# A change to a kernel

A Trainium2 kernel in raw Bass. Each change is traced through the code before it is run; then its result is given, and at the end why.

## The inputs

From the reference program:

~~~python
D_MODEL = 1024
BATCH = 1
SEQ = 1024
DEPTH = 1
D_POOL = D_MODEL
POOL_WINDOWS = (2, 4, 8, 16)
POOL_GROUPS = len(POOL_WINDOWS)
POOL_GROUP_WIDTH = D_POOL // POOL_GROUPS
D_SSM = D_MODEL
SSM_GROUP = 16
SSM_GROUPS = D_SSM // SSM_GROUP
SSM_STATE = 64
DT_MIN = 1e-3
DT_MAX = 1e-1
RMS_EPS = 1e-6
IN_SPLITS = (D_POOL, 2 * D_POOL, 2 * D_POOL + D_SSM, 2 * D_POOL + 2 * D_SSM,
             2 * D_POOL + 2 * D_SSM + D_MODEL)
IN_COLS = 2 * D_POOL + 2 * D_SSM + 2 * D_MODEL
kernel_name = 'hybrid_pool_s5_gated_block'
_drawn_inputs = setup_inputs
def setup_inputs(seed: int = 0) -> dict:
    key = jax.random.key(seed)
    ks = jax.random.split(key, 24)
    f32 = jnp.float32
    def nrm(k, shape, s):
        return jax.random.normal(k, shape, f32) * s
    G, P, H = SSM_GROUPS, SSM_STATE, SSM_GROUP
    n_idx = jnp.arange(P, dtype=f32)
    return {
        'x': nrm(ks[0], (BATCH, SEQ, D_MODEL), 1.0),
        'c': nrm(ks[1], (BATCH, D_MODEL), 1.0),
        'w_ada': nrm(ks[2], (DEPTH, D_MODEL, 3 * D_MODEL), 0.5 * D_MODEL ** -0.5),
        'b_ada': nrm(ks[3], (DEPTH, 3 * D_MODEL), 0.02),
        'norm_pre': 1.0 + nrm(ks[4], (DEPTH, D_MODEL), 0.02),
        'norm_post': 1.0 + nrm(ks[5], (DEPTH, D_MODEL), 0.02),
        'w_in': nrm(ks[6], (DEPTH, D_MODEL, IN_COLS), D_MODEL ** -0.5),
        'pool_w': nrm(ks[7], (DEPTH, POOL_GROUPS, POOL_GROUP_WIDTH, POOL_GROUP_WIDTH),
                      POOL_GROUP_WIDTH ** -0.5),
        'pool_scale': 1.0 + nrm(ks[8], (DEPTH, D_POOL), 0.02),
        'ssm_a_re': -0.5 + nrm(ks[9], (DEPTH, G, P), 0.01),
        'ssm_a_im': math.pi * n_idx + nrm(ks[10], (DEPTH, G, P), 0.01),
        'ssm_log_dt': jax.random.uniform(ks[11], (DEPTH, G), f32,
                                         math.log(DT_MIN), math.log(DT_MAX)),
        'ssm_b_re': nrm(ks[12], (DEPTH, G, P, H), (2 * H) ** -0.5),
        'ssm_b_im': nrm(ks[13], (DEPTH, G, P, H), (2 * H) ** -0.5),
        'ssm_c_re': nrm(ks[14], (DEPTH, G, H, P), P ** -0.5),
        'ssm_c_im': nrm(ks[15], (DEPTH, G, H, P), P ** -0.5),
        'ssm_d': nrm(ks[16], (DEPTH, G, H), 0.5),
        'glu_w': nrm(ks[17], (DEPTH, D_SSM, D_SSM), D_SSM ** -0.5),
        'glu_b': nrm(ks[18], (DEPTH, D_SSM), 0.02),
        'w_branch_pool': nrm(ks[19], (DEPTH, D_POOL, D_MODEL), D_POOL ** -0.5),
        'w_branch_ssm': nrm(ks[20], (DEPTH, D_SSM, D_MODEL), D_SSM ** -0.5),
        'w_out': nrm(ks[21], (DEPTH, D_MODEL, D_MODEL), D_MODEL ** -0.5),
    }
def setup_inputs(seed=0):
    import zlib
    import numpy as np
    out = dict(_drawn_inputs(seed))
    spreads = {}
    factors = {'norm_pre': 6.655,
     'norm_post': 22.46,
     'pool_scale': 25.821,
     'ssm_a_re': 64.0,
     'ssm_a_im': 43.256,
     'ssm_log_dt': 50.68,
     'ssm_b_re': 61.04,
     'ssm_b_im': 61.2,
     'ssm_c_re': 59.496,
     'ssm_c_im': 61.12,
     'glu_w': 6.216,
     'glu_b': 64.0}
    for name, (base, spread) in spreads.items():
        noise = np.random.default_rng([zlib.crc32(name.encode()), seed]).standard_normal(out[name].shape)
        drawn = base * np.exp(spread * noise) if base else spread * noise
        out[name] = __import__('jax').numpy.asarray(drawn.astype(out[name].dtype))
    for name, factor in factors.items():
        out[name] = (out[name] * factor).astype(out[name].dtype)
    return out
~~~

## The kernel

This version passes the check below. Parts that the changes do not touch are left out, as marked.

~~~python
from contextlib import ExitStack
import concourse.bass as bass
from concourse import mybir
from concourse.alu_op_type import AluOpType as ALU
ACT = mybir.ActivationFunctionType
F32 = mybir.dt.float32
F32R = mybir.dt.float32r
I32 = mybir.dt.int32
P = 128
D = 1024
KT = D // P
SEQ = 1024
CH = 8
NC = SEQ // CH
HALF = 512
G = 64
SG = 16
# ... lines 18 to 22 left out
EPS = 1e-6
# ... lines 24 to 47 left out
for a in range(0, KT, 2):
    USES += [("gl", a), ("gl", a + 1), ("ga", a), ("ga", a + 1)]
USES += [("bs", n) for n in range(KT)]
JOBS += [("gl", n) for n in range(KT)] + [("bs", n) for n in range(KT)]
# ... lines 52 to 57 stand in the diff
P1, P2, P6, P5, P3, P4, P7 = range(7)
S_ORDER = [(j, i) for j in range(NP) for i in (P1, P2, P6, P5, P7, P4, P3)]
S_POS = {u: n for n, u in enumerate(S_ORDER)}
RING, BANKS = 8, 5
# ... lines 62 to 71 left out
def previous(p):
    if p == 4:
        return JOB[USES[0]]
    q = p - 2
    while q >= 0 and USES[q][0] == "ga":
        q -= 2
    return None if q < 0 else JOB[USES[q]]
def half_pi_parts():
    unit = 10 ** 35
    rest, parts = 157079632679489661923132169163975144, []
    rest <<= 34
    for bits in (10, 22, 34):
        n = rest // (unit << (34 - bits))
        parts.append(n / 2 ** bits)
        rest -= n * (unit << (34 - bits))
    return parts + [rest / (unit << 34)]
class Steps:
    def __init__(self, eng, sem):
        self.eng, self.sem, self.k = eng, sem, 0
# ... lines 91 to 95 left out
    def do(self, ins):
        self.did(ins)
        self.landed()
def build(nc, x, c_d, cols_d, consts_d, a_re_d, a_im_d, log_dt_d, bc_d, w_ada_d, wstream_d, pool_d, w_out_d, out):
    ctx = ExitStack()
    with ctx:
        def sem(name):
            return ctx.enter_context(nc.semaphore(name))
        def psum(name):
            return ctx.enter_context(nc.psum_tensor(name, [P, 2 * HALF], F32))
# ... lines 106 to 121 left out
        ada = at("ada", b_shape, bop_at)
# ... lines 123 to 130 left out
        gt = [new(f"gt{s}", [P, SEQ]) for s in range(2)]
        mod_out = at("mod_out", [P, 2, D], gt_at)
        rt_at = cur[0]
        rt = [new(f"rt{s}", [P, SEQ]) for s in range(2)]
# ... lines 135 to 140 left out
        def halves(ap):
            return ap.rearrange("p (f m) -> p f m", f=2)
# ... lines 143 to 146 left out
        x_tok = at("x_tok", big, b_at)
# ... lines 148 to 217 left out
        mod_acc = new("mod_acc", [P, 2 * KT])
        g_col = new("g_col", [P, KT])
# ... lines 220 to 223 left out
        stat = new("stat", [P, 6, 8])
        ones = at("ones", [P, P], cur[0])
        pw_raw = new("pw_raw", [P, 4, P])
        gate_row = at("gate_row", [P, D], cur[0])
        silu_row = at("silu_row", [P, D], cur[0])
        zs_t = [gt[1], at("zs_t", [P, SEQ], cur[0])]
# ... lines 230 to 232 left out
        npre, b_ada = cols[:, 0:8], cols[:, 8:32]
        npost, pscale, glu_b = cols[:, 32:40], cols[:, 40:48], cols[:, 48:56]
        ident = consts[:, 0:128]
# ... lines 236 to 239 left out
        ps = [psum("ps0"), psum("ps1"), psa]
        psb = psum("psb")
        banks = [psb[:, HALF:D], ps[1][:, 0:HALF], ps[0][:, 0:HALF], ps[0][:, HALF:D], ps[1][:, HALF:D]]
# ... lines 243 to 246 left out
        b12_d = scratch("b12_d", [4, P, HALF])
# ... lines 248 to 261 left out
            return [sem(name + "0"), sem(name + "1")]
        small_in = sem("small_in")
        ada_in = [sem(f"ada_in{q}") for q in range(KT)]
        tile_in = [sem(f"tile_in{n}") for n in range(KT)]
# ... lines 266 to 271 stand in the diff
        x_sums, x_var, x_root, x_scaled = sem("x_sums"), sem("x_var"), sem("x_root"), sem("x_scaled")
        h_ready, h_done = sem("h_ready"), sem("h_done")
        b12_stored, b12_in, b12_hi, b12_lo = (sem("b12_stored"), sem("b12_in"), sem("b12_hi"),
                                              sem("b12_lo"))
# ... lines 276 to 304 left out
        gate_taken, diag_ready, row_done, row_ready = (sem("gate_taken"), sem("diag_ready"),
                                                       sem("row_done"), sem("row_ready"))
        reload_in = two("reload_in")
# ... lines 308 to 311 left out
        o_sums, o_var, o_root, o_ready = sem("o_sums"), sem("o_var"), sem("o_root"), sem("o_ready")
        out_stored = two("out_stored")
# ... lines 314 to 316 left out
        def slot(u):
            return SLOT[JOB[u]]
        def evicted(u):
            return SLOT[:JOB[u] + 1].count(slot(u))
        x_view = x.rearrange("o (c t) d -> (o t) c d", t=CH)
        o_view = out.rearrange("o (c t) d -> (o t) c d", t=CH)
        def newton(steps, cols_, factor):
            tt, stt, ts = nc.vector.tensor_tensor, nc.vector.scalar_tensor_tensor, nc.vector.tensor_scalar
            var, root, r, t = stat[:, 1, cols_], stat[:, 2, cols_], stat[:, 3, cols_], stat[:, 4, cols_]
            steps.do(nc.vector.reciprocal(r, root))
            steps.do(tt(t, r, r, ALU.mult))
            steps.do(stt(t, t, -0.5, var, ALU.mult, ALU.mult))
            steps.do(stt(t, t, 1.5, r, ALU.add, ALU.mult))
            if factor != 1.0:
                steps.do(ts(t, t, factor, None, ALU.mult))
# ... lines 332 to 362 left out
        def s5_steps(eng, steps):
            do, tt, ts = steps.do, eng.tensor_tensor, eng.tensor_scalar
# ... lines 365 to 381 left out
        def exp(steps, out_, in_, width):
            do = steps.do
            tt, stt, ts = nc.vector.tensor_tensor, nc.vector.scalar_tensor_tensor, nc.vector.tensor_scalar
# ... lines 385 to 397 left out
        def plain_angles(steps):
            do, tt, ts = steps.do, nc.vector.tensor_tensor, nc.vector.tensor_scalar
# ... lines 400 to 402 left out
        def magnitudes(steps):
            do, tt, ts = steps.do, nc.vector.tensor_tensor, nc.vector.tensor_scalar
# ... lines 405 to 409 left out
        def reduced_angles(steps):
            do, stt = steps.do, nc.vector.scalar_tensor_tensor
            k, r, q = (wide[m] for m in ("k", "r", "q"))
            src = wide["ang"]
            for scale in (2048.0, 1.0):
                rounded(steps, k, src, 1.0 / (1.5707963267948966 * scale))
                for part in half_pi_parts():
                    do(stt(r, k, -part * scale, src, ALU.mult, ALU.add))
                    src = r
            rounded(steps, q, k, 0.25)
            do(stt(q, q, -4.0, k, ALU.mult, ALU.add))
        def sine(steps):
            do = steps.do
            tt, stt, ts = nc.vector.tensor_tensor, nc.vector.scalar_tensor_tensor, nc.vector.tensor_scalar
            r, p, z = (wide[m] for m in ("r", "p", "z"))
            do(tt(z, r, r, ALU.mult))
            do(ts(p, z, 1 / 362880, -1 / 5040, ALU.mult, ALU.add))
            do(tt(p, p, z, ALU.mult))
            do(stt(p, p, 1 / 120, z, ALU.add, ALU.mult))
            do(stt(p, p, -1 / 6, z, ALU.add, ALU.mult))
            do(stt(wide["sn"], p, 1.0, r, ALU.add, ALU.mult))
        def cos_sin(steps):
            do = steps.do
            tt, stt, ts = nc.vector.tensor_tensor, nc.vector.scalar_tensor_tensor, nc.vector.tensor_scalar
# ... lines 434 to 451 left out
        def factors(steps):
            do, tt, ts = steps.do, nc.vector.tensor_tensor, nc.vector.tensor_scalar
# ... lines 454 to 464 left out
            do(ts(num, pr[:, :, 7], -1.0, None, ALU.add))
# ... lines 466 to 478 left out
        def powers(steps, *spans):
            do, tt, ts, cmul, square = s5_steps(nc.vector, steps)
# ... lines 481 to 487 left out
        def in_out_coefficients(steps):
            do, tt, ts, cmul, _ = s5_steps(nc.vector, steps)
# ... lines 490 to 493 left out
            do(ts(coef[:, :, 8:16], coef[:, :, 8:16], sign, -1.0, ALU.mult, ALU.mult))
            do(ts(coef[:, :, 16:24], pr[:, :, 0:8], sign, None, ALU.mult))
            ts(coef[:, :, 24:32], pi[:, :, 0:8], -1.0, None, ALU.mult).then_inc(coef_ready, 1)
        def rotations(steps):
            do, tt, ts, cmul, square = s5_steps(nc.gpsimd, steps)
# ... lines 499 to 503 left out
            for at_re, at_im, first, levels in ((48, 64, 0, 4), (32, 40, 4, 3)):
                do(nc.gpsimd.memset(coef[:, :, at_re:at_re + 1], 1.0))
                do(nc.gpsimd.memset(coef[:, :, at_im:at_im + 1], 0.0))
                for l in range(levels):
                    n = 1 << l
                    er = e_re[:, first + l, :].unsqueeze(2).broadcast_to((P, G, n))
                    ei = e_im[:, first + l, :].unsqueeze(2).broadcast_to((P, G, n))
# ... lines 511 to 521 stand in the diff
                if p >= 2:
                    sp.wait_ge(raw_free[p % 2], p // 2)
                sp.dma_start(raw[p % 2][:, :, :], wstream_d[HOST.index(USES[p])]).then_inc(raw_in[p % 2], 16)
            def pair_read(j):
                sp.wait_ge(pair_sum, 4 * j + 4)
                sp.wait_ge(pair_lo, 7 * j + P4 + 1)
            def load_pair(j):
                if j == 0:
                    sp.wait_ge(coef_stored, 16)
                elif j == 1:
# ... lines 532 to 538 left out
            def store_gs(n):
                sp.wait_ge(job_out[slot(("gs", n))], evicted(("gs", n)))
                sp.dma_start(gs_d[n], gt[n % 2][:, :]).then_inc(gs_stored[n % 2], 16)
            sp.dma_start(cols[:, :], cols_d).then_inc(small_in, 16)
            sp.dma_start(consts[:, :], consts_d).then_inc(small_in, 16)
            sp.dma_start(silu_row[:, :], c_d).then_inc(c_in, 16)
            sp.dma_start(par["are"], a_re_d).then_inc(small_in, 16)
            sp.dma_start(par["aim"], a_im_d).then_inc(small_in, 16)
# ... lines 547 to 555 stand in the diff
            load_w(2)
            load_w(3)
            sp.wait_ge(h_done, KT)
            for k in range(4):
                sp.dma_start(b12_d[k], h_full[k][:, HALF:SEQ]).then_inc(b12_stored, 16)
            for n in range(4):
                load_w(n + 4)
                store_gs(n)
            load_w(8)
# ... lines 565 to 572 left out
            def load_cfp(e):
                for q in range(2):
                    half_p = slice(NS * q, NS * q + NS)
                    sp.dma_start((cfp if e == 0 else cfp_a)[half_p, :, :], coef_d[2 * e + q][half_p, :].rearrange("p (g f) -> p g f", f=CF)[:, :, IO:CF]).then_inc(cfp_in, 16)
            def made(chunk):
# ... lines 578 to 581 left out
                elif kind == "sin":
# ... lines 583 to 586 left out
                elif kind == "in":
# ... lines 588 to 597 left out
            def store_pair(j):
# ... lines 599 to 603 left out
                sp.dma_start(pair_d[kind][a], gt[j % 2][:, :]).then_inc(pair_stored[j % 2], 16)
                sp.dma_start(pair_d[kind][a + 1], rt[j % 2][:, :]).then_inc(pair_stored[j % 2], 16)
# ... lines 606 to 612 left out
            sp.wait_ge(job_out[slot(("zs", 0))], evicted(("zs", 0)))
            sp.dma_start(zs_d[0], gt[0][:, :]).then_inc(zs_stored, 16)
# ... lines 615 to 674 left out
            for m in range(KT):
                i, p, last = m // 2, USE["up", m], m == KT - 1
# ... lines 677 to 700 left out
            def load_yp(n):
                sp.wait_ge(yp_stored[n % 2], 16 * (n // 2) + 16)
                sp.dma_start(yp_in[n], yp_d[n]).then_inc(tile_in[n], 16)
# ... lines 704 to 708 left out
            sp.wait_ge(job_out[slot(("zs", 7))], evicted(("zs", 7)))
            sp.dma_start(zs_d[7], pu[:, PAD:]).then_inc(zs_stored, 16)
            sp.wait_ge(mm_done, JOB["pp", 7] + 1)
            def load_gp(n):
                sp.dma_start(gt[0][:, :], gp_d[n]).then_inc(gp_in, 16)
# ... lines 714 to 718 left out
            sp.wait_ge(job_out[slot(("pp", 7))], evicted(("pp", 7)))
            load_gp(0)
            load_w(p + 3)
# ... lines 722 to 728 left out
            for n in range(KT):
                load_w(p + n + 4)
# ... lines 731 to 735 left out
                sp.wait_ge(job_out[slot(("bp", n))], evicted(("bp", n)))
                sp.dma_start(m1_d[n], rt[n % 2][:, :]).then_inc(m1_stored[n % 2], 16)
                if n + 1 < KT:
                    load_gp(n + 1)
            for n in range(2):
                sp.wait_ge(m1_stored[n], 16 * 4)
                sp.dma_start(rt[n][:, :], m1_d[n]).then_inc(reload_in[n], 16)
            sp.wait_ge(yz_done, KT)
            sp.dma_start(silu_row[:, :], c_d).then_inc(c_in, 16)
            for p in range(USE["bp", 0] + KT + 4, USE["bs", 3]):
                load_w(p)
            for n in range(2):
                sp.wait_ge(gs_stored[n], 16 * 4)
                sp.wait_ge(gated, KT - 1 + n)
                sp.dma_start(gt[n][:, :], gs_d[n]).then_inc(g_in[n], 16)
            for n in range(KT):
                sp.wait_ge(in_lo_done, 2 * KT + n + 1)
                sp.dma_start(wo_raw[:, n, :], w_out_d[n * P:n * P + P, :]).then_inc(tile_in[n], 16)
            for n in range(KT):
                if n + 3 < KT:
                    load_w(USE["bs", n + 3])
                sp.wait_ge(m_lo_done, n + 1)
                if n + 2 < KT:
                    sp.dma_start(rt[n % 2][:, :], m1_d[n + 2]).then_inc(reload_in[n % 2], 16)
                    sp.dma_start(gt[n % 2][:, :], gs_d[n + 2]).then_inc(g_in[n % 2], 16)
            for t in range(CH):
# ... lines 762 to 774 stand in the diff
        @block.scalar
        def _(act):
# ... lines 777 to 807 stand in the diff
                act.wait_ge(mm_done, JOB[u] + 1)
                src = ps[slot(u)][:, :]
                if len(dst.shape) == 3:
                    src = src.rearrange("p (t c) -> p t c", c=NC)
                fn(dst, src, func, **kw).then_inc(job_out[slot(u)], 1)
            def t_high(k):
                act.wait_ge(b12_stored, 16 * 4)
                act.wait_ge(t_made, 4 * k + 4)
                fn(t_hi[:, k, :, :], t_f[:, k, :, :], ACT.Copy).then_inc(t_hi_done, 1)
            for n in range(KT):
                if n >= 2:
                    act.wait_ge(gs_stored[n % 2], 16 * (n // 2))
                evac(("gs", n), gt[n % 2][:, :], ACT.Tanh, scale=0.5)
                if n == 0:
                    continue
                if n + 2 < len(FIRST):
                    split_hi(n + 2)
                if n == 5:
                    t_high(0)
                elif n == 6:
# ... lines 828 to 831 left out
            def pair_high(j, i):
                o = 7 * j + i
                s = from_sum(i)
                if s is None:
# ... lines 836 to 840 left out
                elif o >= 4:
                    act.wait_ge(mm_done, JOB[FIRST[-1 if o < 6 else -2]] + 1)
                u = pair_raw[j % 2]
                src = {P1: u[:, 0, 0:4, :], P2: u[:, 0, 4:8, :], P4: u[:, 1, 4:8, :]}.get(i)
                if src is None:
                    src = r_f[o % RING // 4][:, o % 4, :].rearrange("p (k m) -> p k m", m=P)
                fn(r_hi[o % RING // 4][:, o % 4, :].rearrange("p (k m) -> p k m", m=P), src, ACT.Copy).then_inc(pair_hi, 1)
            def copy_p1(j):
# ... lines 849 to 854 left out
                fn(gt[j % 2][:, 0:HALF], banks[S_POS[j, P1] % BANKS], ACT.Copy).then_inc(copied, 1)
            def prep_out(chunk):
                if chunk is None or chunk[0] != "in":
# ... lines 858 to 862 left out
                fn(win_new[:, :, :].rearrange("p g q -> p (g q)"), psa[:, :], ACT.Copy).then_inc(win_ready, 1)
                act.wait_ge(a_done, b + 1)
                act.wait_ge(k_stored, 16 * CH * b)
                fn(ks[:, :, :].rearrange("p g h -> p (g h)"), psb[:, 0:P], ACT.Copy).then_inc(k_taken, 1)
# ... lines 867 to 875 left out
            for j in range(NP):
# ... lines 877 to 890 left out
                else:
                    act.wait_ge(b12_in, 16 * 4)
                    fn(bop[:, 1, 0, :, :], b12[:, :, :], ACT.Copy).then_inc(b12_hi, 1)
# ... lines 894 to 897 left out
                if kind != "us":
                    func, scale = (ACT.Tanh, 0.5) if kind == "gp" else (ACT.Silu, 1.0)
                    act.wait_ge(added, 7 * j + 6)
                    fn(rt[j % 2][:, :], rt[j % 2][:, :], func, scale=scale).then_inc(func_done, 1)
# ... lines 902 to 933 left out
            for m in range(KT):
# ... lines 935 to 944 left out
                if m % 2 == 0:
                    act.wait_ge(pw_in, 16 * i + 16)
                    if i:
                        act.wait_ge(mm_done, JOB["pp", m - 1] + 1)
                    fn(pw_hi[:, :, :], pw_raw[:, :, :], ACT.Copy).then_inc(pw_hi_done, 1)
                if m:
                    store_y(m - 1)
                if m >= 2:
                    act.wait_ge(job_out[slot(("pp", m - 2))], evicted(("pp", m - 2)))
# ... lines 954 to 957 left out
            def in_high(n):
                if n < FROM_TILE:
                    act.wait_ge(tile_in[n], 32)
                    src = yp_in[n]
                else:
                    act.wait_ge(job_out[slot(("pp", n))], evicted(("pp", n)))
                    src = rt[n % 2][:, :]
                fn(hb(0, n), halves(src), ACT.Copy).then_inc(in_hi_done, 1)
# ... lines 966 to 974 left out
            split_hi(USE[following[1]])
            act.wait_ge(y_loaded, 16 * KT)
            for n in range(KT):
                fn(y_hi[:, n, :], y_raw[:, n, :], ACT.Copy).then_inc(in_hi_done, 1)
            for u in following[2:]:
                split_hi(USE[u])
            act.wait_ge(c_in, 32)
            fn(silu_row[:, :], silu_row[:, :], ACT.Silu).then_inc(silu_ready, 1)
            for n in range(KT):
                act.wait_ge(yz_done, KT)
                act.wait_ge(job_out[slot(("bp", 7))], evicted(("bp", 7)))
                if n >= 2:
                    act.wait_ge(gated, n - 1)
                evac(("gl", n), gt[n % 2][:, :], ACT.Tanh, scale=0.5, bias=glub[:, n:n + 1])
                split_hi(USE[("gl", n + 2) if n + 2 < KT else ("bs", n + 2 - KT)])
                act.wait_ge(gated, n + 1)
                fn(hb(0, n), halves(y_raw[:, n, :]), ACT.Copy).then_inc(in_hi_done, 1)
            def m_high(n):
                act.wait_ge(m_sum, n + 1)
                fn(m_hi[:, n, :], rt[n % 2][:, :], ACT.Copy).then_inc(m_hi_done, 1)
            def wo_high(n):
                act.wait_ge(tile_in[n], 16 * 3 if n < FROM_TILE else 16 * 2)
                fn(wo_hi[n], wo_raw[:, n, :], ACT.Copy).then_inc(in_hi_done, 1)
            for n in range(KT - 1):
                if n < KT - 2:
                    split_hi(USE["bs", n] + 2)
                m_high(n)
                if n == 4:
                    act.wait_ge(row_done, 1)
                    fn(gate_row[:, :], psa[:, :], ACT.Copy).then_inc(row_ready, 1)
# ... lines 1005 to 1007 left out
            act.wait_ge(mm_done, JOB["bs", 7] + 1)
# ... lines 1009 to 1013 left out
            for t in range(CH):
                if t:
                    act.wait_ge(o_sums, t)
                if t < CH - 1:
                    act.wait_ge(mm_done, JOB["out", t] + 1)
                    fn(squares[:, :], ps[slot(("out", t))][:, :], ACT.Square, accum_out=stat[:, 0, t:t + 1]).then_inc(o_sums, 1)
                else:
                    for f in range(2):
                        act.wait_ge(mm_done, JOB["out", t] + 1 + f)
                        fn(squares[:, f * HALF:f * HALF + HALF], ps[slot(("out", t))][:, f * HALF:f * HALF + HALF], ACT.Square,
# ... lines 1024 to 1029 stand in the diff
            ts = nc.vector.tensor_scalar
            steps = Steps(dve, dve_step)
            do, did = steps.do, steps.did
            def split_lo(p):
                dve.wait_ge(hi_done, SPLIT[USES[p]] + 1)
                hi, lo = (wx_hi, wx_lo) if p == 2 else (w_hi[p % 2], w_lo[p % 2])
                tt(lo[:, :, :], raw[p % 2][:, :, :], hi[:, :, :].bitcast(F32), ALU.subtract).then_inc(raw_free[p % 2], 1)
            def row_sum(scratch_, row, acc):
# ... lines 1038 to 1076 stand in the diff
            dve.wait_ge(angle_ready, 1)
            factors(steps)
            split_lo(4)
            complex_factor(steps)
            powers(steps, (6, 7, 7, 1), (4, 6, 6, 2))
            split_lo(5)
            powers(steps, (0, 4, 4, 4))
            split_lo(6)
            in_out_coefficients(steps)
            def t_sums(k):
                b11, b12 = h_full[k][:, 0:HALF], h_full[k][:, HALF:SEQ]
                b21, b22 = h_full[k + 4][:, 0:HALF], h_full[k + 4][:, HALF:SEQ]
# ... lines 1089 to 1098 left out
            dve.wait_ge(mm_done, JOB[USES[2]] + 1)
# ... lines 1100 to 1102 left out
            split_lo(7)
# ... lines 1104 to 1108 left out
            split_lo(8)
# ... lines 1110 to 1318 left out
            def yp_out(n):
                dve.wait_ge(mm_done, JOB["pp", n] + 1)
                if n >= 2:
                    dve.wait_ge(yp_stored[n % 2], 16 * (n // 2))
                stt(rt[n % 2][:, :], ps[slot(("pp", n))][:, :], pscale[:, n:n + 1], gt[n % 2][:, :],
                    ALU.mult, ALU.mult).then_inc(job_out[slot(("pp", n))], 1)
# ... lines 1325 to 1346 left out
            def in_low(n):
                dve.wait_ge(in_hi_done, n + 1)
                src = yp_in[n] if n < FROM_TILE else rt[n % 2][:, :]
                tt(hb(1, n), halves(src), hb(0, n).bitcast(F32), ALU.subtract).then_inc(in_lo_done, 1)
# ... lines 1351 to 1355 left out
            def m1_out(n):
                dve.wait_ge(gp_in, 16 * n + 16)
                dve.wait_ge(mm_done, JOB["bp", n] + 1)
                if n >= 2:
                    dve.wait_ge(m1_stored[n % 2], 16 * (n // 2))
                stt(rt[n % 2][:, :], gt[0][:, :], 1.0, ps[slot(("bp", n))][:, :], ALU.add, ALU.mult).then_inc(job_out[slot(("bp", n))], 1)
            def gate_sum(n):
# ... lines 1363 to 1366 left out
                stt(psa[:, :], raw[p % 2][:, :, :].rearrange("p k m -> p (k m)"), 1.0, silu_row[:, :], ALU.mult, ALU.mult,
                    accum_out=mod_acc[:, n % 2:n % 2 + 1]).then_inc(raw_free[p % 2], 1)
                dve.wait_ge(raw_free[p % 2], p // 2 + 1)
                stt(gate_col[:, n:n + 1], mod_acc[:, n % 2:n % 2 + 1], b_ada[:, n + 16:n + 17],
# ... lines 1371 to 1374 left out
            def yz(n):
                dve.wait_ge(zs_in[n % 2], 16 * (n // 2) + 16)
                dve.wait_ge(in_lo_done, KT + n + 1)
                stt(y_raw[:, n, :], zs_t[n % 2][:, :], 0.5, y_raw[:, n, :], ALU.mult, ALU.mult).then_inc(yz_done, 1)
            for n in range(KT):
                split_lo(USE[("bp", n + 1) if n + 1 < KT else ("gl", 0)])
# ... lines 1381 to 1387 left out
            split_lo(USE["gl", 1])
            dve.wait_ge(yz_done, KT)
            for n in range(KT):
                if n == 0:
                    dve.wait_ge(silu_ready, 2)
                gate_sum(n)
                dve.wait_ge(job_out[slot(("gl", n))], evicted(("gl", n)))
                stt(y_raw[:, n, :], gt[n % 2][:, :], 1.0, y_raw[:, n, :], ALU.add, ALU.mult).then_inc(gated, 1)
                split_lo(USE[("gl", n + 2) if n + 2 < KT else ("bs", n + 2 - KT)])
                dve.wait_ge(in_hi_done, 2 * KT + n + 1)
# ... lines 1398 to 1404 stand in the diff
                dve.wait_ge(in_hi_done, 3 * KT + n + 1)
                tt(wo_lo[:, n, :], wo_raw[:, n, :], wo_hi[n].bitcast(F32), ALU.subtract).then_inc(in_lo_done, 1)
            def merge(n):
                q, last = n % 2, n == KT - 1
                if last:
# ... lines 1410 to 1412 left out
                dve.wait_ge(mm_done, JOB["bs", n] + 1)
                stt(gt[q][:, :], gt[q][:, :], 1.0, ps[slot(("bs", n))][:, :], ALU.add, ALU.mult).then_inc(job_out[slot(("bs", n))], 1)
                dve.wait_ge(job_out[slot(("bs", n))], evicted(("bs", n)))
                dve.wait_ge(reload_in[q], 16 * (n // 2) + 16)
                tt(rt[q][:, :], gt[q][:, :], rt[q][:, :], ALU.add).then_inc(m_sum, 1)
                if last:
# ... lines 1419 to 1421 left out
                tt(m_lo[:, n, :], rt[q][:, :], m_hi[:, n, :].bitcast(F32), ALU.subtract).then_inc(m_lo_done, 1)
            for n in range(KT):
                if n < KT - 2:
                    split_lo(USE["bs", n] + 2)
                merge(n)
            for n in range(5, KT):
                wo_low(n)
            dve.wait_ge(row_ready, 1)
# ... lines 1430 to 1451 stand in the diff
            h = tuple(lambda k, f, q=q: bop[:, 2 * (k // 4) + f, q, k % 4, :] for q in range(2))
            def plain(hi, lo):
                return tuple(lambda k, f, x=x: x[:, k, f * HALF:f * HALF + HALF] for x in (hi, lo))
            def k_step(u, k, x_hi, x_lo):
                p = USE[u]
                hi, lo = (wx_hi, wx_lo) if p == 2 else (w_hi[p % 2], w_lo[p % 2])
                for q, (a, b) in enumerate(((hi, x_hi), (hi, x_lo), (lo, x_hi))):
                    for f in range(2):
                        last = mm(ps[slot(u)][:, f * HALF:f * HALF + HALF], a[:, k, :], b(k, f),
                                  start=k == 0 and q == 0, stop=k == KT - 1 and q == 2)
                return last
            def begin(u):
                pe.wait_ge(raw_free[USE[u] % 2], USE[u] // 2 + 1)
                if evicted(u) > 1:
                    pe.wait_ge(job_out[slot(u)], evicted(u) - 1)
            def product(u, xs, split=None):
                begin(u)
                for k in range(KT):
                    if split is not None:
                        pe.wait_ge(in_lo_done, split + k + 1)
                    last = k_step(u, k, *xs)
                last.then_inc(mm_done, 1)
            def x_transposed(k):
# ... lines 1475 to 1484 stand in the diff
            begin(("gs", 1))
            for k in range(KT):
                if k + 2 < KT:
                    x_transposed(k + 2)
                pe.wait_ge(h_done, k + 1)
                for n in range(2):
                    last = k_step(("gs", n), k, *h)
                    if k == KT - 1:
                        last.then_inc(mm_done, 1)
            for u in FIRST[2:]:
                product(u, h)
            def part_a(chunk):
                if chunk is None or chunk[0] != "in":
# ... lines 1498 to 1501 left out
                for g in range(GB):
                    vg = v[:, g, :, :].rearrange("p j h -> p (j h)")
                    last = nc.tensor.transpose(psa[:, g * P:g * P + P], vg, ident)
                last.then_inc(turned, 1)
                pe.wait_ge(k_taken, b)
                for g in range(GB):
                    vg = v[:, g, :, :].rearrange("p j h -> p (j h)")
                    last = mm(psb[:, g * SG:g * SG + SG], vg, cc[:, g, :], start=True, stop=True)
                last.then_inc(a_done, 1)
# ... lines 1511 to 1515 left out
            def half_product(j, i):
# ... lines 1517 to 1521 left out
                elif n in (1, 2):
                    s = 2 - n
                    pe.wait_ge(job_out[s], SLOT[:len(FIRST)].count(s))
                bank = banks[n % BANKS]
                wide_b = {P1: 0, P2: 2, P3: 3}.get(i)
                for k in range(4):
                    if wide_b is None:
# ... lines 1529 to 1532 left out
                    w = slice(k * P, k * P + P)
                    a_hi, a_lo = r_hi[o % RING // 4][:, o % 4, w], r_lo[o % RING // 4][:, o % 4, w]
                    for q, (a, b) in enumerate(((a_hi, b_hi), (a_hi, b_lo), (a_lo, b_hi))):
                        last = mm(bank, a, b, start=k == 0 and q == 0, stop=k == 3 and q == 2)
                last.then_inc(st_done, 1)
# ... lines 1538 to 1548 left out
            def part_b(m):
# ... lines 1550 to 1552 left out
                for g in range(GB):
                    last = mm(psa[:, g * P:g * P + P], win[:, g, :], u_in[m % 2][:, g, :], start=True, stop=True)
                last.then_inc(x_done, 1)
            def part_c(m):
# ... lines 1557 to 1562 left out
                for g in range(GB):
                    mm(psb[:, g * P:g * P + P], taps[:, g, :, :].rearrange("p r h -> p (r h)"), u_in[m % 2][:, g, :],
                       start=True, stop=False)
                    last = mm(psb[:, g * P:g * P + P], wout[:, g, :, :].rearrange("p r h -> p (r h)"), sq[:, g, :],
                              start=False, stop=True)
                last.then_inc(y_done, 1)
            def pool_product(n):
                u = ("pp", n)
                q = n % 2
                pe.wait_ge(job_out[slot(u)], evicted(u) - 1)
                for k in range(2):
                    for p, (a, b) in enumerate(((pw_hi, pool_hi), (pw_hi, pool_lo), (pw_lo, pool_hi))):
                        for f in range(2):
                            last = mm(ps[slot(u)][:, f * HALF:f * HALF + HALF], a[:, 2 * q + k, :],
# ... lines 1577 to 1613 left out
            for n in range(KT):
                product(("bs", n), h, 2 * KT if n == 0 else None)
                if n == 3:
                    pe.wait_ge(diag_ready, KT + 1)
                    for f in range(2):
                        last = mm(psa[:, f * HALF:f * HALF + HALF], ones[:, :], gate_row[:, f * HALF:f * HALF + HALF],
# ... lines 1620 to 1641 left out
def kernel(x, c, w_ada, b_ada, norm_pre, norm_post, w_in, pool_w, pool_scale,
# ... lines 1643 to 1649 left out
    def tiles(w):
        w = np.asarray(w)
        return w.reshape(w.shape[0] // P, P, w.shape[1] // P, P).transpose(2, 1, 0, 3)
    ada = np.asarray(w_ada[0]).T.reshape(3 * KT, P, D)
# ... lines 1654 to 1705 left out
~~~

## The check

Each version is built for the chip and then run in the instruction-level simulator with its race detector on. The run must end, and the outputs must be finite and agree with the reference within bounds. A version can fail by a data race, a semaphore race, a deadlock, NaN or inf, wrong values, a read of memory that it has not written, or a refusal by the build. The simulator fills memory that was never written with NaN and refuses most reads of bytes that still belong to an earlier tile. The race detector takes semaphore waits and drains, with what follows from them, as order. Queue order serves between TensorE's matmuls and transposes, except in the row-tile case below; on another engine it does not order a compute instruction's write after an earlier compute instruction's read, whatever the distance. It also counts as data races, when nothing orders them, two engines on one PSUM bank and 32-partition quadrant, reads included; two matmuls from different row tiles of one tiling mode into one bank and quadrant; and two Pool instructions in which different Q7 cores both read or both write the same 16 partitions, the cores being counted from each operand's start partition. A wait on an engine's compute instruction covers its earlier compute instructions. Most reads of SBUF or PSUM bytes last written under another tensor's name are refused, padding included.

## Change 1, to the kernel above

~~~diff
--- before.py
+++ after.py
@@ -52,6 +52,7 @@
 JOBS += [("out", t) for t in range(KT)]
 USE = {u: p for p, u in enumerate(USES)}
 JOB = {u: j for j, u in enumerate(JOBS)}
+X_TILES_ACT, X_TILES_DVE = ((0, 1, 2, 3), (5, 7)), ((), (4, 6))
 SLOT = [j if j < 3 else (j - 1) % 2 for j in range(len(JOBS))]
 SPLIT = {u: s for s, u in enumerate([u for u in USES if u[0] != "ga"])}
 FROM_TILE = 6
@@ -266,6 +267,7 @@
         raw_in, raw_free = two("raw_in"), two("raw_free")
         hi_done, mm_done = sem("hi_done"), sem("mm_done")
         job_out = two("job_out") + [sem("job_out2")]
+        v_sums, shifted, shift_done = sem("v_sums"), sem("shifted"), sem("shift_done")
         c_in, silu_ready, mod_ready = sem("c_in"), sem("silu_ready"), sem("mod_ready")
         mod_acc_done = sem("mod_acc_done")
         xt_done, h_hi_done = sem("xt_done"), sem("h_hi_done")
@@ -511,11 +513,9 @@
                     cmul(coef[:, :, at_re + n:at_re + 2 * n], coef[:, :, at_im + n:at_im + 2 * n],
                          coef[:, :, at_re:at_re + n], coef[:, :, at_im:at_im + n], er, ei,
                          tmp_c[:, :, 0:n], tmp_d[:, :, 0:n])
-        def store_out(sp, t):
-            parts = [slice(0, HALF), slice(HALF, D)] if t == CH - 1 else [slice(0, D)]
-            for n, part in enumerate(parts):
-                sp.wait_ge(o_ready, t + 1 + n)
-                sp.dma_start(o_view[t][:, part], gt[t % 2][:, part]).then_inc(out_stored[t % 2], 16)
+        def store_out(sp, t, n=0, part=slice(0, D)):
+            sp.wait_ge(o_ready, t + 1 + n)
+            sp.dma_start(o_view[t][:, part], gt[t % 2][:, part]).then_inc(out_stored[t % 2], 16)
         @block.sync
         def _(sp):
             def load_w(p):
@@ -547,9 +547,9 @@
             sp.dma_start(par["ldt"], log_dt_d).then_inc(small_in, 16)
             for t in range(CH):
                 sp.dma_start(x_tok[:, t, :], x_view[t]).then_inc(tile_in[t], 16)
-            load_w(0)
-            load_w(1)
             for k in range(KT):
+                if k in (1, 2):
+                    load_w(k - 1)
                 for f in range(2):
                     sp.dma_start(ada[:, 2 * (k // 4) + f, :, k % 4, :],
                                  w_ada_d.rearrange("(s k) p m -> k p s m", s=2)[k][:, :, f * HALF:f * HALF + HALF]).then_inc(ada_in[k], 16)
@@ -762,13 +762,21 @@
                 if t >= 2:
                     store_out(sp, t - 2)
                 sp.dma_start(rt[t % 2][:, :], x_view[t]).then_inc(reload_in[t % 2], 16)
-            for t in range(CH - 2, CH):
-                store_out(sp, t)
+            store_out(sp, CH - 2)
+            store_out(sp, CH - 1, 0, slice(0, HALF))
             for s in range(2):
                 sp.wait_ge(out_stored[s], 16 * (4 + s))
         @block.gpsimd
         def _(pool):
             steps = Steps(pool, pool_step)
+            pool.wait_ge(silu_ready, 1)
+            pool.wait_ge(v_sums, 2)
+            for k in range(1, KT):
+                pool.wait_ge(ada_in[k], 32)
+                if k > 1:
+                    pool.wait_ge(shift_done, k - 1)
+                rows = ada[:, 2 * (k // 4):2 * (k // 4) + 2, :, k % 4, :]
+                nc.gpsimd.tensor_tensor(halves(rt[1][:, :]), rows[:, :, 0, :], halves(silu_row[:, :]), ALU.mult).then_inc(shifted, 1)
             pool.wait_ge(angle_ready, 1)
             rotations(steps)
             pool.sem_inc(tabled, 1)
@@ -777,31 +785,44 @@
             fn = nc.scalar.activation
             def split_hi(p):
                 act.wait_ge(raw_in[p % 2], 16 * (p // 2) + 16)
-                if previous(p) is not None:
+                if p == 2:
+                    act.wait_ge(xt_done, KT)
+                elif previous(p) is not None:
                     act.wait_ge(mm_done, previous(p) + 1)
                 fn((wx_hi if p == 2 else w_hi[p % 2])[:, :, :], raw[p % 2][:, :, :], ACT.Copy).then_inc(hi_done, 1)
             act.wait_ge(c_in, 16)
             fn(silu_row[:, :], silu_row[:, :], ACT.Silu).then_inc(silu_ready, 1)
             act.wait_ge(small_in, 16 * 5)
             fn(glub[:, :], glu_b, ACT.Copy, scale=0.5)
-            for half_ in range(2):
-                for t in range(4 * half_, 4 * half_ + 4):
+            fn(stat[:, 5, 0:1], ident[:, 0:1], ACT.Sqrt)
+            done = 0
+            for half_, tiles in enumerate(X_TILES_ACT):
+                for t in tiles:
                     act.wait_ge(tile_in[t], 16)
-                    if t:
-                        act.wait_ge(x_sums, t)
-                    fn(gt[t % 2][:, :], x_tok[:, t, :], ACT.Square, accum_out=stat[:, 0, t:t + 1]).then_inc(x_sums, 1)
+                    if done:
+                        act.wait_ge(x_sums, done)
+                    fn(gt[done % 2][:, :], x_tok[:, t, :], ACT.Square, accum_out=stat[:, 0, t:t + 1]).then_inc(x_sums, 1)
+                    done += 1
                 act.wait_ge(x_var, half_ + 1)
                 cols4 = slice(4 * half_, 4 * half_ + 4)
                 fn(stat[:, 2, cols4], stat[:, 1, cols4], ACT.Sqrt).then_inc(x_root, 1)
             split_hi(0)
-            split_hi(1)
+            def shift_sum(k):
+                if k in range(1, KT):
+                    act.wait_ge(shifted, k)
+                    fn(rt[1][:, :], rt[1][:, :], ACT.Copy, accum_out=mod_acc[:, k:k + 1]).then_inc(shift_done, 1)
             for k in range(KT):
                 act.wait_ge(xt_done, k + 1)
                 act.wait_ge(mod_ready, 2 * k + 2)
                 fn(h_full[k][:, :], xt[k % 2][:, :], ACT.Identity, bias=s_col[:, k:k + 1],
                    scale=g_col[:, k:k + 1]).then_inc(h_ready, 1)
+                if k:
+                    shift_sum(k + 1)
                 act.wait_ge(h_ready, k + 1)
                 fn(hb(0, k), halves(h_full[k][:, :]), ACT.Copy).then_inc(h_hi_done, 1)
+                if k == 0:
+                    split_hi(1)
+                    shift_sum(1)
             split_hi(2)
             act.wait_ge(h_done, KT)
             def evac(u, dst, func, **kw):
@@ -1024,6 +1045,7 @@
                            accum_out=stat[:, 5 * f, t:t + 1]).then_inc(o_sums, 1)
                 act.wait_ge(o_var, t + 1)
                 fn(stat[:, 2, t:t + 1], stat[:, 1, t:t + 1], ACT.Sqrt).then_inc(o_root, 1)
+            store_out(act, CH - 1, 1, slice(HALF, D))
         @block.vector
         def _(dve):
             tt, stt = nc.vector.tensor_tensor, nc.vector.scalar_tensor_tensor
@@ -1038,39 +1060,58 @@
                 return stt(scratch_, row, 1.0, halves(silu_row[:, :]), ALU.mult, ALU.mult, accum_out=acc)
             dve.wait_ge(small_in, 16 * 5)
             plain_angles(steps)
-            reduced_angles(steps)
+            def square_sum(t):
+                dve.wait_ge(tile_in[t], 16)
+                stt(rt[1][:, :], x_tok[:, t, :], 1.0, x_tok[:, t, :], ALU.mult, ALU.mult,
+                    accum_out=stat[:, 0, t:t + 1]).then_inc(v_sums, 1)
             for half_ in range(2):
                 cols4 = slice(4 * half_, 4 * half_ + 4)
-                dve.wait_ge(x_sums, 4 * half_ + 4)
+                for n, t in enumerate(X_TILES_DVE[half_]):
+                    if n:
+                        dve.wait_ge(v_sums, n)
+                    square_sum(t)
+                dve.wait_ge(x_sums, sum(len(X_TILES_ACT[i]) for i in range(half_ + 1)))
+                if half_:
+                    dve.wait_ge(v_sums, 2)
                 ts(stat[:, 1, cols4], stat[:, 0, cols4], 1.0 / D, EPS, ALU.mult, ALU.add).then_inc(x_var, 1)
                 dve.wait_ge(x_root, half_ + 1)
                 newton(steps, cols4, 1.0)
                 for t in range(4 * half_, 4 * half_ + 4):
                     ts(diag[:, t, :], ident, stat[:, 4, t:t + 1], None, ALU.mult).then_inc(x_scaled, 1)
                 if half_ == 0:
-                    sine(steps)
-            split_lo(0)
-            split_lo(1)
-            dve.wait_ge(silu_ready, 1)
-            do(ts(g_col[:, :], b_ada[:, KT:2 * KT], 1.0, None, ALU.add))
+                    dve.wait_ge(silu_ready, 1)
+                    do(ts(g_col[:, :], b_ada[:, KT:2 * KT], 1.0, None, ALU.add))
             def scale_shift(k):
                 dve.wait_ge(ada_in[k], 32)
                 rows = ada[:, 2 * (k // 4):2 * (k // 4) + 2, :, k % 4, :]
                 row_sum(halves(mod_out[:, 0, :]), rows[:, :, 1, :], mod_acc[:, KT + k:KT + k + 1]).then_inc(mod_acc_done, 1)
-                row_sum(halves(mod_out[:, 1, :]), rows[:, :, 0, :], mod_acc[:, k:k + 1]).then_inc(mod_acc_done, 1)
-                dve.wait_ge(mod_acc_done, 2 * k + 2)
+                if k == 0:
+                    row_sum(halves(mod_out[:, 1, :]), rows[:, :, 0, :], mod_acc[:, k:k + 1]).then_inc(mod_acc_done, 1)
+                dve.wait_ge(mod_acc_done, k + 2 if k else 2)
                 stt(g_col[:, k:k + 1], mod_acc[:, KT + k:KT + k + 1], g_col[:, k:k + 1], npre[:, k:k + 1],
                     ALU.add, ALU.mult).then_inc(mod_ready, 1)
+            def shift(k):
+                if k:
+                    dve.wait_ge(shift_done, k)
                 tt(s_col[:, k:k + 1], mod_acc[:, k:k + 1], b_ada[:, k:k + 1], ALU.add).then_inc(mod_ready, 1)
             def split_h(k):
                 dve.wait_ge(h_hi_done, k + 1)
                 tt(hb(1, k), halves(h_full[k][:, :]), hb(0, k).bitcast(F32), ALU.subtract).then_inc(h_done, 1)
-            for k in range(KT):
+            scale_shift(0)
+            shift(0)
+            split_lo(0)
+            scale_shift(1)
+            split_h(0)
+            shift(1)
+            split_lo(1)
+            for k in range(2, KT):
                 scale_shift(k)
-                if k:
-                    split_h(k - 1)
+                shift(k)
+                split_h(k - 1)
             split_h(KT - 1)
             split_lo(2)
+            reduced_angles(steps)
+            sine(steps)
             cos_sin(steps)
             split_lo(3)
             magnitudes(steps)
@@ -1398,7 +1439,7 @@
                 dve.wait_ge(gated, n + 1)
                 tt(hb(1, n), halves(y_raw[:, n, :]), hb(0, n).bitcast(F32), ALU.subtract).then_inc(in_lo_done, 1)
             dve.wait_ge(gate_taken, KT)
-            nc.vector.memset(ones[:, :], 1.0).then_inc(diag_ready, 1)
+            nc.vector.memset(ones[:, :], 0.5).then_inc(diag_ready, 1)
             for k in range(KT):
                 ts(gate_row[:, k * P:k * P + P], ident, gate_col[:, k:k + 1], None, ALU.mult).then_inc(diag_ready, 1)
             def wo_low(n):
@@ -1430,22 +1471,31 @@
             for t in range(CH):
                 one = slice(t, t + 1)
                 last = t == CH - 1
-                bank = ps[slot(("out", t))]
-                dve.wait_ge(o_sums, t + 1 + last)
-                if last:
-                    do(tt(stat[:, 0, one], stat[:, 0, one], stat[:, 5, one], ALU.add))
-                ts(stat[:, 1, one], stat[:, 0, one], 0.25 / D, EPS, ALU.mult, ALU.add).then_inc(o_var, 1)
-                dve.wait_ge(o_root, t + 1)
-                newton(steps, one, 0.5)
+                u = ("out", t)
+                bank, g, r = ps[slot(u)], gt[t % 2], rt[t % 2]
                 if t >= 2:
                     dve.wait_ge(out_stored[t % 2], 16 * (t // 2))
-                parts = [slice(0, HALF), slice(HALF, D)] if last else [slice(0, D)]
-                for n, part in enumerate(parts):
-                    stt(gt[t % 2][:, part], bank[:, part], stat[:, 4, one], gate_row[:, part],
-                        ALU.mult, ALU.mult).then_inc(job_out[slot(("out", t))], 1)
-                    dve.wait_ge(job_out[slot(("out", t))], evicted(("out", t)) + n)
-                    dve.wait_ge(reload_in[t % 2], 16 * (5 + t // 2))
-                    tt(gt[t % 2][:, part], gt[t % 2][:, part], rt[t % 2][:, part], ALU.add).then_inc(o_ready, 1)
+                if not last:
+                    dve.wait_ge(o_sums, t + 1)
+                    ts(stat[:, 1, one], stat[:, 0, one], 0.25 / D, EPS, ALU.mult, ALU.add).then_inc(o_var, 1)
+                    tt(g[:, :], bank[:, :], gate_row[:, :], ALU.mult).then_inc(job_out[slot(u)], 1)
+                    parts = [slice(0, D)]
+                else:
+                    parts = [slice(0, HALF), slice(HALF, D)]
+                    for n, part in enumerate(parts):
+                        dve.wait_ge(mm_done, JOB[u] + 1 + n)
+                        tt(g[:, part], bank[:, part], gate_row[:, part], ALU.mult).then_inc(job_out[slot(u)], 1)
+                        dve.wait_ge(o_sums, t + 1 + n)
+                        if n == 0:
+                            do(ts(stat[:, 0, one], stat[:, 0, one], 0.25 / D, EPS, ALU.mult, ALU.add))
+                        else:
+                            stt(stat[:, 1, one], stat[:, 5, one], 0.25 / D, stat[:, 0, one], ALU.mult, ALU.add).then_inc(o_var, 1)
+                dve.wait_ge(o_root, t + 1)
+                newton(steps, one, 1.0)
+                dve.wait_ge(job_out[slot(u)], evicted(u) + len(parts) - 1)
+                dve.wait_ge(reload_in[t % 2], 16 * (5 + t // 2))
+                for part in parts:
+                    stt(g[:, part], g[:, part], stat[:, 4, one], r[:, part], ALU.mult, ALU.add).then_inc(o_ready, 1)
         @block.tensor
         def _(pe):
             mm = nc.tensor.matmul
@@ -1475,10 +1525,11 @@
                 if k >= 2:
                     pe.wait_ge(h_ready, k - 1)
                 for t in range(CH):
+                    if k == 0:
+                        pe.wait_ge(x_scaled, t + 1)
                     last = mm(xt[k % 2][:, t * P:t * P + P], x_tok[:, t, k * P:k * P + P], diag[:, t, :],
                               start=True, stop=True)
                 last.then_inc(xt_done, 1)
-            pe.wait_ge(x_scaled, CH)
             x_transposed(0)
             x_transposed(1)
             begin(("gs", 0))
~~~

### Trace

1. Inventory, in diff order.
 - `X_TILES_ACT`, `X_TILES_DVE`: who squares which x tile.
 - New semaphores `v_sums`, `shifted`, `shift_done`.
 - `store_out` takes one part per call.
 - SP: `load_w(0)` and `load_w(1)` move inside the ada loop; the last tile's halves split between SP and ACT.
 - Pool: seven products of ada shift rows and `silu_row` into `rt[1]`.
 - ACT: `split_hi(2)` waits `xt_done`; a Sqrt into `stat[:, 5, 0:1]`; six square tiles; `shift_sum` in place on `rt[1]`; `split_hi(1)` later.
 - ACT tail: `store_out(act, CH - 1, 1, ...)`.
 - DVE: `square_sum`, a reordered h phase, angles moved later.
 - DVE: `ones` becomes 0.5; output loop rewritten.
 - PE: `x_scaled` waited per tile.

2. Square sums. ACT takes tiles 0,1,2,3 on `gt[done % 2]`, reaching `x_sums` 4, then 5 and 7, reaching 6. DVE waits 4, then 4+2=6, plus `v_sums` 2. Tiles 4 and 6 both use `rt[1]`, with `wait_ge(v_sums, 1)` between. `stat[:, 0, 4:8]` has four writers' columns, all waited. The dummy Sqrt reads `ident` after `small_in` 80, which is all five loads.

3. Does PE read a tile before its load? `x_scaled` t+1 for t=0..3 follows `x_sums` 4, which follows ACT's `tile_in` waits. For t=4..7 it follows `x_sums` 6 and DVE's own `tile_in[4]`, `tile_in[6]` waits. The `k == 0` pass reaches 8 before any later k. Each load is covered.

4. Pool/ACT shift chain. k=1 waits `ada_in[1]` 32, `silu_ready` 1, `v_sums` 2, so DVE has finished with `rt[1]`. ACT's `shift_sum(1)` waits `shifted` 1. For k=2 Pool waits `shift_done` 1; for k=7, `shift_done` 6. Pool operands are SBUF, and each Q7 core keeps its own 16 partitions. What else lies over `rt[1]` is set in left-out lines.

5. Does ACT overwrite ada rows that Pool still reads? `ada[:, 2 * (k // 4) + f, 0, k % 4, :]` has the indices of `hb(0, k)`, and ada sits at `bop_at`. `shift_sum(k)` runs in trip k-1 and waits `shifted` k; `hb(0, k)` is written in trip k. Row 0 is read by DVE before `mod_ready` 2. The order holds.

6. Possible deadlock in the h phase.
 - DVE emits scale 0, shift 0 (`mod_ready` 2), `split_lo(0)` (`hi_done` 1), scale 1, `split_h(0)`, shift 1, `split_lo(1)`.
 - `shift(1)` needs `shift_done` 1, given after ACT trip 0 and `split_hi(1)`; those need `mod_ready` 2, `xt_done` 1 and `raw_in[1]`.
 - ACT trip 1 needs `mod_ready` 4, after `shift(1)`. PE's two `begin` calls need `split_lo(0)` and `split_lo(1)`; neither needs a third transpose.
 - Middle, k=4: `shift(4)` needs `shift_sum(4)` in ACT trip 3, needing `mod_ready` 8, already given, and `xt_done` 4. PE's transpose 3 needs `h_done` 1.
 - Last, k=7: `shift_sum(7)` is in trip 6, needing `mod_ready` 14 and `xt_done` 7. Transpose 6 follows `h_done` 4, from `split_h(3)` at DVE k=4. No cycle.
 - `mod_acc_done`: 2 at k=0, 3 at k=1, 9 at k=7, matching `k + 2 if k else 2`.

7. `split_hi(2)` drops its wait on job 0. `wx_hi` is not `w_hi[0]`, so job 0's weights survive. If it lies on x_tok, `xt_done` 8 covers PE's reads, and `x_var` 2 covers ACT's and DVE's square reads. Its placement is left out.

8. Angles move after `split_lo(2)`. `angle_ready` is waited later in DVE's own list, and Pool reaches it after the shift products. The placement of `wide` is left out.

9. Output arithmetic. Old: bank · (0.5·rstd) · gate. New: bank · gate_row, with `ones` at 0.5 giving gate/2, then rstd with factor 1.0. Equal. For the last tile (s0·0.25/D + EPS) + s5·0.25/D equals the old sum. The multiply takes one PSUM input.

10. Store counts. `o_ready` reaches 7 after t=6, then 8 and 9; SP waits 8, ACT waits 9. `out_stored[0]` ends at 64, `out_stored[1]` at 80, as waited. t=7 waits 48, before its own stores exist.

11. Who reads the out banks? Removed line: `dve.wait_ge(o_sums, t + 1 + last)` stood ahead of every DVE read of `bank`. For t=0..6 the new code keeps `dve.wait_ge(o_sums, t + 1)` ahead of `tt(g[:, :], bank[:, :], ...)`, so ACT's Square has finished.

12. Last tile, t=7. DVE runs `dve.wait_ge(mm_done, JOB[u] + 1 + n)`, then `tt(g[:, part], bank[:, part], ...)`, and only after that `dve.wait_ge(o_sums, t + 1 + n)`. ACT runs `act.wait_ge(mm_done, JOB["out", t] + 1 + f)`, then Square on `ps[slot(("out", t))][:, f * HALF:f * HALF + HALF]`. Each half is 512 fp32, 2 KiB, one bank, all four quadrants. For n=f=0 both engines start at `mm_done` J+1 on the same bank.

13. Could another wait order them? ACT's earlier waits in trip 7 are `o_sums` 7, its own count, and `o_var` 7 from trip 6; DVE increments `o_var` for t=6 before its t=7 read. ACT never waits on this `job_out` before its Square. On DVE's side, `out_stored[1]` 48 and `o_root` 7 precede ACT's t=7 Square. Nothing orders the pair. Half 1 repeats it: DVE has waited only `o_sums` 8, while ACT's second Square raises 9. The Trainium skill's PSUM page states that ScalarE-read with VectorE-read on one bank and quadrant raises `PSUM_COLLISION`.

14. Weighing. The h-phase chain closes by printed waits. The last tile leaves DVE and ACT reading one PSUM bank with no order on either half, on every schedule, and the check counts reads. The forecast is a data race at the final output tile.

Verdict before the run: it fails with a data race (chance of passing: 4 in 100).

### Result

The version failed with a data race.

~~~text
PsumBankConflict: PSUM bank conflict (core 0): Activation READ(ps0) and the earlier DVE READ(ps0) both use PSUM bank 2, partitions 0-31, and nothing orders them: the earlier instruction is DVE instruction #874 and engine Activation is only synchronized with DVE instructions through #867.
Prior Instruction I-3990 : DVE TensorTensor wait:S[mm_done]>=66 out=[dt.float32@gt1_59_set:[[1024, 128], [1, 512]]] in=[dt.float32@ps0_set:[[1024, 128], [1, 512]], dt.float32@gate_row_143_set:[[1024, 128], [1, 512]]] op=AluOpType.mult  update:S[job_out0]++1
Current Instruction I-2107 : ACT Activation wait:S[mm_done]>=66 out=[dt.float32@squares_57_set:[[1024, 128], [1, 512]], dt.float32@stat_140_set+7:[[48, 128], [1, 1]]] in=[dt.float32@ps0_set:[[1024, 128], [1, 512]], 0, 1, 0] func=ActivationFunctionType.Square  update:S[o_sums]++1
~~~

## Trying a fix

Steps 12 and 13 found this. I-3990 is DVE's multiply of half 0 and I-2107 ACT's Square, both released by mm_done 66 on ps0, bank 2. Moving each half's o_sums wait ahead of its multiply mends both halves and keeps the early multiply.

~~~diff
--- before.py
+++ after.py
@@ -1484,7 +1484,6 @@
                     parts = [slice(0, HALF), slice(HALF, D)]
                     for n, part in enumerate(parts):
-                        dve.wait_ge(mm_done, JOB[u] + 1 + n)
+                        dve.wait_ge(o_sums, t + 1 + n)
                         tt(g[:, part], bank[:, part], gate_row[:, part], ALU.mult).then_inc(job_out[slot(u)], 1)
-                        dve.wait_ge(o_sums, t + 1 + n)
                         if n == 0:
                             do(ts(stat[:, 0, one], stat[:, 0, one], 0.25 / D, EPS, ALU.mult, ALU.add))
~~~

`o_sums` 8 and 9 complete after ACT's two Squares, each of which waited on `mm_done`, so every DVE read follows both the matmuls and ACT's read of its bank. While DVE reads half 0, ACT may square half 1 in another bank. No count changes, and ACT's Squares wait on nothing that DVE does for tile 7, so no cycle arises. What remains is a fault in the last stores or in the values that the race hid; both were recounted above. Chance of passing: 90 in 100.

The patched version passed the check.

The pass confirms that waiting for `o_sums` before each multiply removes the conflict and that the check finds no second fault behind it; the patched version was not run on a chip. The patch cures the fault and gives up the multiply's start beside Square on the same half. Making ACT's Square wait for that half's `job_out` increment instead would keep DVE's start on `mm_done`; that alternative was not run.

## Why change 1 failed

The deciding rule is the check's: two engines on one PSUM bank and quadrant need an order, reads included. In the starting kernel `dve.wait_ge(o_sums, t + 1 + last)` stood before every DVE read of the last tile's banks, so both Squares had completed. By the PSUM page, colliding readers on a chip mostly get wrong data. This kernel on a chip: not run.

The trace in hindsight. Step 12 decided it, from the order of the `mm_done` and `o_sums` waits; step 13 ruled out the other waits. One clause of step 13 says more than the printed lines show: they do not put `out_stored[1]` 48 before ACT's t=7 Square. The verdict needs only that this count can be reached without that Square, since it comes from the stores of tiles 1, 3 and 5. The message confirms the first-half pair; the second-half pair follows from the code and is not named by the message.

Step 5 rested on the definition of `hb`, which is left out. The layout doubts of steps 4, 7 and 8 (what lies over `rt[1]`, where `wx_hi` and `wide` stand) also rested on left-out lines. The patched version leaves those parts unchanged, so its pass shows no fault there that the check catches. The same holds for the h-phase chain of step 6.

To carry over. When a change lets one engine read a PSUM bank earlier, list every access of another engine to the same bank and quadrants, whatever releases it; here it was the same `mm_done` value. Check that a semaphore wait or a drain, or what follows from them, orders each pair, two reads included, and treat a last tile split into halves on its own.
